# A change to a kernel

A Trainium2 kernel in Tile. Each change is traced through the code before it is run; then its result is given, and at the end why.

## The inputs

From the reference program:

~~~python
D_MODEL = 2048
BATCH = 1
SEQ = 512
DEPTH = 1
SGU_WIDTH = D_MODEL // 2
SGU_CHUNK = 128
SGU_GROUPS = 8
SGU_GROUP_DIM = SGU_WIDTH // SGU_GROUPS
HY_WIDTH = D_MODEL // 2
HY_ORDER = 2
HY_SHORT = 3
HY_EMB = 33
HY_BANDS = (HY_EMB - 1) // 2
HY_FILTER_HIDDEN = 64
HY_DIRS = 2
HY_DECAY_TARGET = 1e-2
HY_FAST_DECAY = 0.3
HY_SLOW_DECAY = 1.5
HY_FILTER_INIT_SCALE = 0.05
N_BRANCHES = 2
D_FF = 4 * D_MODEL
IN_WIDTH = 2 * SGU_WIDTH + (HY_ORDER + 1) * HY_WIDTH + N_BRANCHES * D_MODEL
N_MOD = 6
DEEPNORM_ALPHA = (2.0 * DEPTH) ** 0.25
DEEPNORM_BETA = (8.0 * DEPTH) ** -0.25
LN_EPS = 1e-5
kernel_name = "hybrid_gmlp_hyena_deepnorm_adaln_block"
~~~

The reference program's inputs, by name, type and shape:

~~~text
x: float32 [1, 512, 2048]
c: float32 [1, 2048]
w_ada: float32 [1, 2048, 12288]
b_ada: float32 [1, 12288]
w_in: float32 [1, 2048, 9216]
b_in: float32 [1, 9216]
sgu_ln_g: float32 [1, 1024]
sgu_ln_b: float32 [1, 1024]
sgu_w: float32 [1, 8, 128, 128]
sgu_b: float32 [1, 8, 128]
hy_conv_w: float32 [1, 3, 3072]
hy_conv_b: float32 [1, 3072]
hy_w1: float32 [1, 33, 64]
hy_b1: float32 [1, 64]
hy_w2: float32 [1, 64, 64]
hy_b2: float32 [1, 64]
hy_freq: float32 [1, 64]
hy_w3: float32 [1, 64, 4096]
hy_skip: float32 [1, 2, 1024]
w_branch_a: float32 [1, 1024, 2048]
w_branch_b: float32 [1, 1024, 2048]
w_o: float32 [1, 2048, 2048]
b_o: float32 [1, 2048]
ln1_g: float32 [1, 2048]
ln1_b: float32 [1, 2048]
w_m1: float32 [1, 2048, 8192]
b_m1: float32 [1, 8192]
w_m2: float32 [1, 8192, 2048]
b_m2: float32 [1, 2048]
ln2_g: float32 [1, 2048]
ln2_b: float32 [1, 2048]
~~~

## The kernel

This version passes the check below. Parts that the changes do not touch are left out, as marked.

~~~python
import math
from contextlib import ExitStack
import numpy as np
import concourse.bass as bass
import concourse.tile as tile
from concourse import mybir
from concourse._compat import with_exitstack
from concourse.masks import make_identity
F32 = mybir.dt.float32
F32R = mybir.dt.float32r
AF = mybir.ActivationFunctionType
OP = mybir.AluOpType
PSUM = bass.MemoryType.PSUM
DRAM = bass.MemoryType.DRAM
P = 128
D = 2048
L = 512
KC = D // P
W = 1024
FF = 8192
SLAB = 8
NSLAB = FF // (SLAB * P)
# ... lines 23 to 25 left out
ALPHA = 2.0 ** 0.25
N2 = 2 * L
TWO_PI = 2.0 * math.pi
C1 = 6.28125
C2 = float(np.float32(np.round((TWO_PI - C1) * 2.0 ** 21) / 2.0 ** 21))
C3 = float(np.float32(TWO_PI - C1 - C2))
MAGIC = 1.5 * 2.0 ** 23
@with_exitstack
def block_kernel(ctx: ExitStack, tc: tile.TileContext, t):
    nc = tc.nc
    const = ctx.enter_context(tc.tile_pool(name="const", bufs=1))
    heap = ctx.enter_context(tc.tile_pool(name="heap", bufs=39))
    actp = ctx.enter_context(tc.tile_pool(name="actp", bufs=KC))
    wts = ctx.enter_context(tc.tile_pool(name="wts", bufs=3))
    small = ctx.enter_context(tc.tile_pool(name="small", bufs=2))
    dram = ctx.enter_context(tc.tile_pool(name="dram", bufs=1, space=DRAM))
    psum = ctx.enter_context(tc.tile_pool(name="psum", bufs=8, space=PSUM))
    ALL = slice(0, L)
    HALVES = slice(0, L // 2), slice(L // 2, L)
    def slot(name, dt=F32):
        return heap.tile([P, 512], dt, name=name, tag="slot")
    def slot_pair(name):
        return slot(name + "h", F32R), slot(name + "l", F32R)
    def act_pair(kc):
        both = actp.tile([P, 1024], F32R, name=f"act{kc}", tag="act")
        return both[:, 0:512], both[:, 512:1024]
    def bank(name):
        return psum.tile([P, 512], F32, name=name, tag="bank")
    def f32(ap):
        return ap.bitcast(F32)
    def load(dst, src):
        nc.sync.dma_start(dst, src)
        return dst
    def split(src, hi, lo):
        nc.scalar.copy(hi, src)
        nc.vector.tensor_tensor(lo, src, f32(hi), op=OP.subtract)
    def blocks():
        w_in, w_o, w1, w2 = t["w_in"], t["w_o"], t["w_m1"], t["w_m2"]
        for kp in range(8):
            for cg in (4, 5):
                yield w_in, cg, kp
        def groups():
            for cg in (6, 7, 8, 9, 14):
                yield w_in, cg
            for cg in range(4):
                if cg < 3:
                    yield w_in, 15 + cg
                yield t["w_b"], cg
            for cg in (2, 3, 10, 0, 1):
                yield w_in, cg
            for cg in range(4):
                yield t["w_a"], cg
                if cg < 3:
                    yield w_in, 11 + cg
            for cg in (0, 1, 2, 3, 2, 3):
# ... lines 81 to 87 stand in the diff
        for w, cg in groups():
            for kp in range(w.shape[1]):
                yield w, cg, kp
    class Weights:
        def __init__(self):
            self.blocks = blocks()
            self.raw, self.ready, self.kept, self.used = [], [], {}, set()
            self.ahead, self.done = 1, False
        def load(self):
            w, cg, kp = next(self.blocks, (None, 0, 0))
            if w is None:
                self.done = True
                return
            raw = wts.tile([P, 1024], F32, name="wraw", tag="wraw")
# ... lines 102 to 114 stand in the diff
                self.ready.append((hi, lo, what))
                self.load()
# ... lines 117 to 165 stand in the diff
                background.pop(0)()
            yield
    def dense(*args, **kw):
        out = []
        for _ in dense_steps(out, *args, **kw):
            pass
        return out
    def rstd_of(var):
        ve, sd, y, q, r = (small.tile(list(var.shape), F32, name=f"rs{k}", tag=f"rs{k}") for k in range(5))
        nc.vector.tensor_scalar(ve, var, 0.0, LN_EPS, op0=OP.max, op1=OP.add)
        nc.scalar.activation(sd, ve, AF.Sqrt)
        nc.vector.reciprocal(y, sd)
        nc.vector.tensor_mul(q, y, y)
        nc.vector.tensor_mul(q, q, ve)
        nc.vector.tensor_scalar(q, q, -0.5, 1.5, op0=OP.mult, op1=OP.add)
        nc.vector.tensor_mul(r, y, q)
        return r
    def cload(name, shape):
        return load(const.tile(list(shape), F32, name="c_" + name), t[name])
    hw1 = cload("hw1", (EMB, HID))
    featT = load(slot("featT")[:EMB], t["featT"])
    hcol = cload("hcol", (HID, 3))
    hw2 = cload("hw2", (HID, HID))
    bada = cload("bada", (P, 6, KC))
    cond = const.tile([P, D], F32, name="cond")
    for h in range(4):
        c_ = slice(512 * h, 512 * (h + 1))
        load(cond[:, c_], t["c"][:, c_].broadcast_to([P, 512]))
    ident = const.tile([P, P], F32, name="ident")
# ... lines 195 to 202 stand in the diff
        def __init__(self, order, room=lambda: 0):
            self.order, self.raw, self.room = [(m, kc, h) for m, kc in order for h in range(2)], [], room
        def load(self):
            early = sum(r[0] for r in self.raw)
            more = early < min(self.room(), 8)
            if self.order and (more or len(self.raw) - early < 3):
                m, kc, h = self.order.pop(0)
                if more:
                    raw = actp.tile([P, 1024], F32, name="araw", tag="act")
                else:
                    raw = wts.tile([P, 1024], F32, name="araw", tag="araw")
                load(raw, t["ada"][m, kc, h])
                self.raw.append((more, raw, m, kc, h))
        def step(self):
            _, raw, m, kc, h = self.raw.pop(0)
            nc.vector.scalar_tensor_tensor(raw, raw, 1.0, cond[:, 1024 * h:1024 * (h + 1)], op0=OP.mult,
                                           op1=OP.mult, accum_out=dots[:, m, kc, h:h + 1])
            if len(self.raw) < 8:
                self.load()
    def mod_sum(m, kc):
# ... lines 223 to 228 stand in the diff
        def __init__(self, w, x, hid, out):
            self.out = out[:HID]
            ps = bank("flt")
            nc.tensor.matmul(ps[:HID], w, x, start=True, stop=True)
            nc.scalar.activation(self.out, ps[:HID], AF.Identity, bias=hfb[:, hid:hid + 1], scale=hcol[:, 2:3])
        def finish(self):
            s, k = self.out, slot("sine_k")[:HID]
            nc.vector.tensor_scalar(k, s, 1.0 / TWO_PI, MAGIC, op0=OP.mult, op1=OP.add)
            nc.vector.tensor_scalar(k, k, -MAGIC, None, op0=OP.add)
            for c in (C1, C2, C3):
                nc.vector.scalar_tensor_tensor(s, k, -c, s, op0=OP.mult, op1=OP.add)
            nc.vector.tensor_scalar(s, s, math.pi, -math.pi, op0=OP.min, op1=OP.max)
            nc.scalar.activation(s, s, AF.Sin)
            return s
    def table(name, tiles):
        out = [load(slot(name), t[name][i]) for i in range(tiles)]
        def columns(k):
            return out[k // 4][:, k % 4 * P:(k % 4 + 1) * P]
        return columns
    class Forward:
        def __init__(self, src, cs):
            self.src, self.cs = src, cs
        def minus(self, out, a, b):
            if self.cs:
                nc.vector.scalar_tensor_tensor(out, a, -1.0, b, op0=OP.mult, op1=OP.add)
            else:
                nc.vector.tensor_tensor(out, a, b, op=OP.subtract)
        def even(self):
            ee = bank("f_ee")
            nc.tensor.matmul(ee, fc(4 * self.cs), self.src[0], start=True, stop=True)
            self.e0, self.ea = slot("bf_e0"), slot("bf_ea")
            nc.scalar.copy(self.e0, ee)
            self.eo = bank("f_eo")
            nc.tensor.matmul(self.eo, fc(4 * self.cs + 1), self.src[2], start=True, stop=True)
        def odd(self):
            self.o = []
            for cols in ((2, 3), (6, 8)) if self.cs == 0 else ((6, 7), (2, 9)):
                o = bank("f_o")
                for i, k in enumerate(cols):
                    nc.tensor.matmul(o, fc(k), self.src[2 * i + 1], start=(i == 0), stop=(i == 1))
                self.o.append(o)
        def sums(self, tiles):
            nc.vector.tensor_tensor(self.ea, self.e0, self.eo, op=OP.add)
            self.minus(self.e0, self.e0, self.eo)
            for half, e in enumerate((self.ea, self.e0)):
                o = self.o[half]
                nc.vector.tensor_tensor(tiles[half], e, o, op=OP.add)
                self.minus(tiles[2 + half], e, o)
    PARTS = [(o, hf, cs) for o, hf in ((1, 1), (1, 0), (0, 0), (0, 1)) for cs in range(2)]
    class Filters:
        def __init__(self):
            self.one = Sine(hw1, featT, 0, slot("sine"))
            self.a2 = slot("sine")
            nc.gpsimd.memset(self.a2[HID:], 0.0)
            nc.gpsimd.memset(self.a2[HID:HID + 1, 0:1], 1.0)
            self.src, self.raw, self.stores, self.kept, self.win = [], [], [], {}, []
        def middle(self):
            self.two = Sine(hw2, self.one.finish(), 1, self.a2)
        def ready(self):
            self.two.finish()
            self.a2 = self.a2.rearrange("h (p k) -> h k p", k=4)
        def fetch(self, n):
            o, hf, cs = PARTS[n]
            if cs == 0:
                w = [slot("w3") for _ in range(2)]
                for d in range(2):
                    load(w[d][:HID], t["w3"][o, hf, d])
                both = slot("w3p")
                load(both[HID:HID + 1], t["skip"][o, hf:hf + 1])
                self.raw.append((w, both))
            if n in (0, 2):
                for i in (2, 3) if hf else (0, 1):
                    self.win.append(load(actp.tile([P, 1024], F32, name="win", tag="act"), t["win"][i]))
        def mixed(self, n):
            if n % 2 == 0:
                self.w, self.sum = self.raw.pop(0)
                wf, wb = (w[:HID] for w in self.w)
                nc.gpsimd.tensor_tensor(self.sum[:HID], wf, wb, op=OP.add)
                nc.gpsimd.tensor_tensor(wf, wf, wb, op=OP.subtract)
        def taps(self, n):
            hf, cs = PARTS[n][1:]
            k, w = (HID, self.w[0]) if cs else (HID + 1, self.sum)
            src = []
            for cl in range(4):
                ps = bank("flt")
                nc.tensor.matmul(ps, self.a2[:k, cl, :], w[:k], start=True, stop=True)
                x = slot("flt")
# ... lines 316 to 338 left out
    def first_input(kc, xt):
        mod_sum(slice(0, 2), kc)
        hi, lo = act_pair(kc)
        sc, sh = mod[:, 1, kc:kc + 1], mod[:, 0, kc:kc + 1]
        nc.scalar.activation(hi, xt, AF.Identity, bias=sh, scale=sc)
        nc.scalar.activation(xt, xt, AF.Identity, bias=sh, scale=sc)
        nc.gpsimd.tensor_tensor(lo, xt, f32(hi), op=OP.subtract)
# ... lines 346 to 362 left out
    for s_, c_ in zip(silu, quarters):
        nc.scalar.activation(s_, c_, AF.Sigmoid)
    ada = Modulation(((m, kc) for kc in range(KC) for m in range(2)), lambda: KC - 2 - len(h1) - (4 if flt.win else 0))
    for _ in range(3):
# ... lines 367 to 369 left out
    for s_, c_ in zip(silu, quarters):
        nc.vector.tensor_tensor(c_, c_, s_, op=OP.mult)
# ... lines 372 to 380 left out
        for _ in range(4):
# ... lines 382 to 385 left out
    for _ in range(5):
# ... lines 387 to 390 left out
    for n in range(8):
# ... lines 392 to 399 left out
        sums = flt.transform(n)
# ... lines 401 to 411 left out
    weights.ahead = 2
# ... lines 413 to 415 left out
    for kp in range(8):
# ... lines 417 to 433 left out
        ps = bank("tr")
# ... lines 435 to 439 left out
    class Conv:
        def __init__(self, o, hf):
            self.o, self.hf, self.u, self.c, self.s, self.k = o, hf, [], [], [], []
# ... lines 443 to 465 left out
        def times(self, i):
            ck, sk = self.k[i]
            c_, s_, x = self.c[i], self.s[i], slot("prod")
# ... lines 469 to 474 left out
        def fold(self, part):
            def both(a, b):
# ... lines 477 to 496 left out
        ps = bank("inv")
        for cs in range(2):
            nc.tensor.matmul(ps, ic(4 * cs + COLUMN[cl]), y[cl][cs], start=(cs == 0), stop=(cs == 1))
        nc.vector.tensor_tensor(gate, ps, gate, op=OP.mult)
# ... lines 501 to 504 left out
        ps = bank("inv2")
# ... lines 506 to 514 left out
    def do(f, *args):
        return lambda: f(*args)
# ... lines 517 to 523 left out
    def between(conv):
# ... lines 525 to 532 left out
    def merged(*parts):
        out = {}
        for p_ in parts:
            for k, v in p_.items():
                out.setdefault(k, []).extend(v)
        return out
# ... lines 539 to 542 left out
    def last(conv):
# ... lines 544 to 552 left out
    def gate(branch, cg, stages=None):
        ps = dense(t["w_in"], 10 + 4 * branch + cg, 8, h1, stages=stages)
# ... lines 555 to 561 left out
    gates = [gate(1, 0, merged(last(c2[1]), back(c2[0], x20, 2)))]
    for _ in range(3):
        ada.load()
    background.extend([ada.step] * 96 + [lambda: (ada.step(), ada.step())] * 16)
    mix = []
    for cg in range(4):
        if cg < 3:
            gates.append(gate(1, cg + 1, back(c2[1], x21, 1) if cg == 0 else None))
        sg = gates.pop(0)
        ps = dense(t["w_b"], cg, 4, Bp)
        for i in range(4):
            nc.vector.tensor_tensor(sg[i], sg[i], ps[i], op=OP.mult)
            mix.append(sg[i])
    zv = [[None, None] for _ in range(4)]
    mv = const.tile([P, 4, 2], F32, name="mv")
    st = const.tile([P, 4, 2, 6], F32, name="st")
    for hf in range(2):
        bb = load(slot("bvb"), t["b_v"][hf:hf + 1].broadcast_to([P, 512]))
        ps = dense(t["w_in"], 2 + hf, 8, h1, by_token=True)
        for i in range(4):
            zv[i][hf] = slot(f"zv{i}{hf}")
            nc.vector.tensor_tensor(zv[i][hf], ps[i], bb, op=OP.add)
        for i in range(4):
            nc.scalar.activation(zv[i][hf], zv[i][hf], AF.Gelu)
        for i in range(4):
            nc.vector.bn_stats(st[:, i, hf], zv[i][hf])
    def normed():
        for i in range(4):
            nc.vector.bn_aggr(mv[:, i], st[:, i])
        return rstd_of(mv[:, :, 1])
    def norm_rows(hf):
        return [load(slot("sln"), t[n][hf:hf + 1].broadcast_to([P, 512])) for n in ("sgu_g", "sgu_lb")]
    def norm(hf, i):
        (lg, lb), z = ln_rows[hf], zv[i][hf]
        nc.vector.tensor_scalar(z, z, mv[:, i, 0:1], rv[:, i:i + 1], op0=OP.subtract, op1=OP.mult)
        nc.vector.tensor_tensor(z, z, lg, op=OP.mult)
        nc.vector.tensor_tensor(z, z, lb, op=OP.add)
    def rows(hf):
        sgu_rows[hf] = load(slot("sw"), t["sgu_w"][hf]), load(slot("sb"), t["sgu_b"][hf:hf + 1].broadcast_to([P, 512]))
    def spatial(hf, k, out):
        sw, sb = sgu_rows[hf]
        s = slice(k * P, (k + 1) * P)
        ps = bank("mix")
        for i in range(4):
            nc.tensor.matmul(ps[:, i * P:(i + 1) * P], zv[i][hf][:, s], sw[:, s], start=True, stop=True)
        m_ = slot("mixed")
        nc.vector.tensor_tensor(m_.rearrange("c (n q) -> c n q", n=4), ps.rearrange("c (n q) -> c n q", n=4),
                                sb[:, None, s].to_broadcast([P, 4, P]), op=OP.add)
        out.append(m_)
    Ap = []
    mixed = [], []
    sgu_rows = [None, None]
    rv = normed()
    ln_rows = [norm_rows(hf) for hf in range(2)]
    stages = {1 + i: [do(norm, 0, i)] for i in range(4)}
    stages.update({5: [do(norm, 1, 0)], 6: [do(norm, 1, 1), do(rows, 0)], 7: [do(norm, 1, 2), do(norm, 1, 3)]})
    sg = gate(0, 0, stages)
    for hf in range(2):
        stages = {k: [do(spatial, k // 3, i, mixed[k // 3]) for i in (2 * (k % 3) - 2, 2 * (k % 3) - 1)]
                  for k in (1, 2, 4, 5)} if hf == 0 else {}
        if hf == 0:
            stages[3] = [do(rows, 1)]
        ps = dense(t["w_in"], hf, 8, h1, stages=stages)
        for i in range(4):
            u, n = slot("u"), 4 * hf + i
            nc.scalar.activation(u, ps[i], AF.Gelu, bias=bin_c[:, n:n + 1], scale=1.0)
            nc.vector.tensor_tensor(mixed[hf][i], mixed[hf][i], u, op=OP.mult)
        for u in mixed[hf]:
            Ap.append(slot_pair("A"))
            split(u, *Ap[-1])
    mp = []
    def parts(kc):
        hi, lo = act_pair(kc)
        split(mix[kc], hi, lo)
        mp.append((hi, lo))
    for cg in range(4):
        if cg:
            sg = gate(0, cg)
        ps = dense(t["w_a"], cg, 4, Ap,
                   stages={k: [do(parts, 3 * k + j) for j in range(3)] for k in range(4)} if cg == 3 else None)
        for i in range(4):
            m_ = mix[4 * cg + i]
            nc.vector.tensor_tensor(sg[i], sg[i], ps[i], op=OP.mult)
            nc.vector.tensor_tensor(m_, m_, sg[i], op=OP.add)
    assert not background
    for m in (2, 4, 3, 5):
# ... lines 648 to 828 stand in the diff
        f = []
        if s:
# ... lines 831 to 868 stand in the diff
        return math.pi * (((2 * k[None, :] + 1) * (4 * p + cl)[:, None]) % (2 * N2)) / N2
    cols = [fn(angles(cl)) for fn in (np.cos, np.sin) for cl in (0, 2, 1, 3)]
    fwd = np.zeros((3, 128, 512), np.float32)
    inv = np.zeros((2, 128, 512), np.float32)
    for i, m in enumerate(cols + [-cols[7], -cols[3]]):
        fwd[i // 4, :, i % 4 * 128:(i % 4 + 1) * 128] = m
        if i < 8:
            inv[i // 4, :, i % 4 * 128:(i % 4 + 1) * 128] = m.T / L
    return fwd, inv
def _features():
    f = np.float32
    tt = np.linspace(0.0, 1.0, L).astype(f)[:, None]
    omega = f(2.0 * math.pi) * np.arange(L, dtype=f)[:, None] / f(L)
    bands = np.linspace(1e-4, (EMB - 1) // 2 - 1, (EMB - 1) // 2).astype(f)[None, :]
    arg = (bands * omega).astype(f)
    feats = np.concatenate([tt, np.cos(arg), -np.sin(arg)], axis=-1).astype(f)
    lo, hi = math.log(1e-2) / 1.5, math.log(1e-2) / 0.3
    deltas = np.abs(np.linspace(lo, hi, W)).astype(f)[None, :]
    win = np.exp((-tt * deltas).astype(f)).astype(f)
    return np.ascontiguousarray(feats.T), win
def _blocks(w, pairs_last=True):
    k, n = w.shape
    a = w.reshape(k // 256, 2, 128, n // 512, 512).transpose(3, 0, 2, 1, 4)
    return np.ascontiguousarray(a).reshape(n // 512, k // 256, 128, 1024)
def _layout(x, c, w_ada, b_ada, w_in, b_in, sgu_ln_g, sgu_ln_b, sgu_w, sgu_b,
            hy_conv_w, hy_conv_b, hy_w1, hy_b1, hy_w2, hy_b2, hy_freq, hy_w3, hy_skip,
            w_branch_a, w_branch_b, w_o, b_o, ln1_g, ln1_b,
            w_m1, b_m1, w_m2, b_m2, ln2_g, ln2_b):
    con = np.ascontiguousarray
    col = lambda v: con(v.reshape(-1, 128).T)
    feats, win = _features()
    fwd, inv = _transforms()
    a = {}
    a["c"] = con(c)
    a["featT"], a["fwd"], a["inv"] = feats, fwd, inv
    a["win"] = con(win.reshape(128, 2, 2, 2, 512).transpose(3, 1, 0, 2, 4)).reshape(4, 128, 1024)
    a["hw1"], a["hw2"] = con(hy_w1[0]), con(hy_w2[0])
    a["hcol"] = con(np.stack([hy_b1[0], hy_b2[0], hy_freq[0]], axis=1))
    a["w3"] = con(hy_w3[0].reshape(HID, 2, 2, 2, 512).transpose(2, 3, 1, 0, 4))
    a["skip"] = con(hy_skip[0].reshape(2, 2, 512))
    a["xT"] = con(x[0].T).reshape(KC, 128, L)
    a["ada"] = con(w_ada[0].T.reshape(6, KC, 128, 2, 1024).transpose(0, 1, 3, 2, 4))
    a["bada"] = con(b_ada[0].reshape(6, KC, 128).transpose(2, 0, 1))
    a["w_in"] = _blocks(w_in[0])
    a["bin"] = col(b_in[0])
    a["b_v"] = con(b_in[0][W:2 * W]).reshape(2, 512)
    cw = np.concatenate([hy_conv_w[0], hy_conv_b[0][None]], axis=0)
    a["hcw"] = con(cw.reshape(4, 24, 128).transpose(2, 1, 0))
    a["sgu_g"], a["sgu_lb"] = con(sgu_ln_g[0]).reshape(2, 512), con(sgu_ln_b[0]).reshape(2, 512)
# ... lines 918 to 925 stand in the diff
    return a
def kernel(**inputs):
    import concourse.bacc as _bacc
    from concourse.bass_utils import run_bass_kernel_spmd as _run
    arrays = _layout(**{k: np.asarray(v) for k, v in inputs.items()})
    nc = _bacc.Bacc("TRN2", target_bir_lowering=False, num_devices=1)
    t, feed = {}, {}
# ... lines 933 to 941 stand in the diff
~~~

## The check

Each version is built for the chip and then run in the instruction-level simulator with its race detector on. The run must end, and the outputs must be finite and agree with the reference within bounds. A version can fail by a data race, a semaphore race, a deadlock, NaN or inf, wrong values, a read of memory that it has not written, or a refusal by the build. The simulator fills memory that was never written with NaN and refuses most reads of bytes that still belong to an earlier tile. Tile gives a tile its slot at its first write; tiles of one tag take their slots in the order in which the code first writes them, while other ready work may be reordered; a deadlock over slots is found when the kernel is built. The race detector takes semaphore waits and drains, with what follows from them, as order. Queue order serves between TensorE's matmuls and transposes, except in the row-tile case below; on another engine it does not order a compute instruction's write after an earlier compute instruction's read, whatever the distance. It also counts as data races, when nothing orders them, two engines on one PSUM bank and 32-partition quadrant, reads included; two matmuls from different row tiles of one tiling mode into one bank and quadrant; and two Pool instructions in which different Q7 cores both read or both write the same 16 partitions, the cores being counted from each operand's start partition. A wait on an engine's compute instruction covers its earlier compute instructions. Most reads of SBUF or PSUM bytes last written under another tensor's name are refused, padding included.

## Change 1, to the kernel above

~~~diff
--- before.py
+++ after.py
@@ -81,7 +81,7 @@
                 yield w_o, cg
             for s in range(NSLAB):
                 n = SLAB // 4
-                for cg in range(n) if s else (0, 1, 0, 1):
+                for cg in range(n) if s else (0, 0, 1):
                     yield w1, s * n + cg
                 for cg in (0, 1, 2, 3):
                     yield w2, s * 4 + cg
@@ -102,13 +102,20 @@
             load(raw, w[cg, kp])
             self.raw.append((raw, (w.name, cg, kp)))
         def tiles(self, what):
-            if what[0] == t["w_m2"].name and what[1] >= NSLAB * 4 - 2:
+            if self.keeps(what):
                 both = [actp.tile([P, 1024], F32R, name="wkeep", tag="act") for _ in range(2)]
                 self.kept[what] = both
                 return both
             return [wts.tile([P, 1024], F32R, name=n, tag=n) for n in ("whi", "wlo")]
+        def keeps(self, what):
+            return what[0] == t["w_m2"].name and what[1] >= NSLAB * 4 - 2
         def prepare(self):
-            while self.raw and len(self.ready) <= self.ahead:
+            for _ in range(4):
+                if not self.raw:
+                    return
+                ring = sum(not self.keeps(r[2]) for r in self.ready)
+                if ring > self.ahead and not self.keeps(self.raw[0][1]):
+                    return
                 raw, what = self.raw.pop(0)
                 hi, lo = self.tiles(what)
                 split(raw, hi, lo)
@@ -117,49 +124,34 @@
         def take(self, w, cg, kp):
             if (w.name, cg, kp) in self.used:
                 return self.kept[w.name, cg, kp]
-            self.prepare()
+            if not self.done or self.raw:
+                self.prepare()
             hi, lo, what = self.ready.pop(0)
             self.used.update(k for k in self.kept if k == what)
             assert what == (w.name, cg, kp), (what, w.name, cg, kp)
             return hi, lo
     weights = Weights()
     background = []
-    def dense_steps(out, w, cg, pairs, act, tok=ALL, by_token=False, stages=None, tail=None):
+    def dense_steps(out, w, cg, pairs, act, tok=ALL, by_token=False, stages=None):
         n = tok.stop - tok.start
         full = [bank(f"d{i}") for i in range(4)]
         out.extend(b[:, :n] for b in full)
-        def products(i, kp, hi, lo):
+        for kp in range(pairs):
+            hi, lo = weights.take(w, cg, kp)
             for j in range(2):
                 kc = 2 * kp + j
                 ah, al = act[kc]
                 first, last = kc == 0, kc == 2 * pairs - 1
-                if by_token:
-                    s = slice(i * P, (i + 1) * P)
-                    c = slice(512 * j, 512 * (j + 1))
-                    terms = (ah[:, s], hi[:, c]), (ah[:, s], lo[:, c]), (al[:, s], hi[:, c])
-                else:
-                    s = slice(512 * j + i * P, 512 * j + (i + 1) * P)
-                    terms = (hi[:, s], ah[:, tok]), (hi[:, s], al[:, tok]), (lo[:, s], ah[:, tok])
-                for m, (a, b) in enumerate(terms):
-                    nc.tensor.matmul(out[i], a, b, start=first and m == 0, stop=last and m == 2)
-                if not tail or kp < pairs - 2:
-                    yield
-        kept = []
-        for kp in range(pairs):
-            hi, lo = weights.take(w, cg, kp)
-            if tail and kp >= pairs - 2:
-                kept.append((kp, hi, lo))
-                if len(kept) == 2:
-                    for i in range(4):
-                        for k_ in kept:
-                            for _ in products(i, *k_):
-                                pass
-                        tail(i, out[i])
-            else:
-                live = [products(i, kp, hi, lo) for i in range(4)]
-                for _ in range(2):
-                    for g in live:
-                        next(g)
+                for i in range(4):
+                    if by_token:
+                        s = slice(i * P, (i + 1) * P)
+                        c = slice(512 * j, 512 * (j + 1))
+                        terms = (ah[:, s], hi[:, c]), (ah[:, s], lo[:, c]), (al[:, s], hi[:, c])
+                    else:
+                        s = slice(512 * j + i * P, 512 * j + (i + 1) * P)
+                        terms = (hi[:, s], ah[:, tok]), (hi[:, s], al[:, tok]), (lo[:, s], ah[:, tok])
+                    for m, (a, b) in enumerate(terms):
+                        nc.tensor.matmul(out[i], a, b, start=first and m == 0, stop=last and m == 2)
             for f in (stages or {}).get(kp, ()):
                 f()
             if background:
@@ -195,8 +187,6 @@
     make_identity(nc, ident)
     inv_d = const.tile([P, 1], F32, name="inv_d")
     nc.vector.memset(inv_d, 1.0 / D)
-    mean4 = const.tile([P, P], F32, name="mean4")
-    nc.vector.memset(mean4, 1.0 / 512.0)
     dots = const.tile([P, 6, KC, 2], F32, name="dots")
     mod = const.tile([P, 6, KC], F32, name="mod")
     class Modulation:
@@ -223,6 +213,7 @@
         nc.vector.tensor_tensor(mod[:, m, kc], dots[:, m, kc, 0], dots[:, m, kc, 1], op=OP.add)
         nc.vector.tensor_tensor(mod[:, m, kc], mod[:, m, kc], bada[:, m, kc], op=OP.add)
     spec = dram.tile([2, 2, 4, 2, P, 512], F32, name="spec")
+    grow = dram.tile([2, D], F32, name="grow")
     hfb = const.tile([HID, 2], F32, name="hfb")
     nc.vector.tensor_scalar(hfb, hcol[:, 0:2], hcol[:, 2:3], None, op0=OP.mult)
     class Sine:
@@ -648,181 +639,154 @@
         mod_sum(m, slice(0, KC))
     for kc in range(12, KC):
         parts(kc)
-    class Norm:
-        def __init__(self):
-            self.s, self.s2, self.shift = slot("ln_s"), slot("ln_s2"), slot("ln_k")
-            self.rs, self.mr = slot("ln_r"), slot("ln_m")
-            self.rest = []
-        def first(self, chunks):
-            tot = slot("ln_t")
-            nc.vector.tensor_tensor(tot, chunks[0], chunks[1], op=OP.add)
-            for c_ in chunks[2:]:
-                nc.vector.tensor_tensor(tot, tot, c_, op=OP.add)
-            ps = bank("ln_shift")
-            nc.tensor.matmul(ps, mean4, tot, start=True, stop=True)
-            nc.scalar.copy(self.shift, ps)
-        def shifted(self, c_, eng=nc.vector):
-            eng.tensor_tensor(c_, c_, self.shift, op=OP.subtract)
-        def add(self, chunks, fresh=False, tok=ALL):
-            s, s2 = self.s[:, tok], self.s2[:, tok]
-            sq = []
-            for c_ in chunks:
-                sq.append(s2 if fresh and not sq else slot("ln_sq")[:, tok])
-                nc.scalar.activation(sq[-1], c_, AF.Square)
-            for i, c_ in enumerate(chunks):
-                if fresh and i == 0:
-                    nc.gpsimd.tensor_copy(s, c_)
-                else:
-                    nc.gpsimd.tensor_tensor(s, s, c_, op=OP.add)
-                    nc.vector.tensor_tensor(s2, s2, sq[i], op=OP.add)
-        def add_one(self, c_, tok):
-            sq = slot("ln_sq")[:, tok]
-            nc.scalar.activation(sq, c_, AF.Square)
-            nc.gpsimd.tensor_tensor(self.s[:, tok], self.s[:, tok], c_, op=OP.add)
-            self.catch_up(tok)
-            self.rest.append(sq)
-        def catch_up(self, tok):
-            for sq in self.rest:
-                nc.vector.tensor_tensor(self.s2[:, tok], self.s2[:, tok], sq, op=OP.add)
-            self.rest = []
-        def sums(self, tok):
-            ps = bank("ln_ps")
-            for k, acc in enumerate((self.s, self.s2)):
-                for i in range(2):
-                    c0 = tok.start + i * P
-                    nc.tensor.matmul(ps[:, 2 * k + i:2 * k + i + 1], acc[:, c0:c0 + P], inv_d, start=True, stop=True)
-            v, m = (small.tile([P, 2], F32, name=f"ln_{k}", tag=f"ln_{k}") for k in "vm")
-            nc.vector.tensor_copy(m, ps[:, 0:2])
-            nc.vector.tensor_mul(v, m, m)
-            nc.vector.tensor_tensor(v, ps[:, 2:4], v, op=OP.subtract)
-            r = rstd_of(v)
-            nc.vector.scalar_tensor_tensor(m, m, -1.0, r, op0=OP.mult, op1=OP.mult)
-            self.cols = r, m
-        def spread(self, tok):
-            ps = bank("ln_b")
-            for k, src in enumerate(self.cols):
-                for i in range(2):
-                    c0 = (2 * k + i) * P
-                    nc.tensor.matmul(ps[:, c0:c0 + P], src[:, i:i + 1].to_broadcast([P, P]), ident,
-                                     start=True, stop=True)
-            nc.scalar.copy(self.rs[:, tok], ps[:, 0:256])
-            nc.scalar.copy(self.mr[:, tok], ps[:, 256:512])
-        def scale(self, x, tok):
-            nc.vector.tensor_tensor(x, x, self.rs[:, tok], op=OP.mult)
-        def move(self, x, tok, eng):
-            eng.tensor_tensor(x, x, self.mr[:, tok], op=OP.add)
     warm = small.tile([P, 1], F32, name="warm", tag="warm")
     nc.scalar.activation(warm, inv_d, AF.Sqrt)
-    cols = cload("cols", (P, 6, KC))
+    cols = cload("cols", (P, 2, KC))
     bm1 = cload("bm1", (P, FF // P))
-    b_o, ln1_g, ln1_b, b_m2, ln2_g, ln2_b = (cols[:, i] for i in range(6))
-    lnc = const.tile([P, 5, KC], F32, name="lnc")
-    gbo, a2, s2, ag, ab = (lnc[:, i] for i in range(5))
-    g1, sc2, sh2, g2 = mod[:, 2], mod[:, 4], mod[:, 3], mod[:, 5]
-    nc.vector.tensor_mul(gbo, g1, b_o)
+    ln1_g, ln1_b = (cols[:, i] for i in range(2))
+    lnc = const.tile([P, 2, KC], F32, name="lnc")
+    a2, s2 = (lnc[:, i] for i in range(2))
+    sc2, sh2 = mod[:, 4], mod[:, 3]
     nc.vector.tensor_mul(a2, ln1_g, sc2)
     nc.vector.tensor_mul(s2, ln1_b, sc2)
     nc.vector.tensor_tensor(s2, s2, sh2, op=OP.add)
-    nc.vector.tensor_scalar(ag, ln1_g, ALPHA, None, op0=OP.mult)
-    nc.vector.tensor_mul(ab, g2, b_m2)
-    nc.vector.scalar_tensor_tensor(ab, ln1_b, ALPHA, ab, op0=OP.mult, op1=OP.add)
-    r1 = []
-    ln1 = Norm()
-    def residual_load(cg):
-        r1.extend(load(slot("xr"), t["xT"][n]) for n in range(4 * cg, 4 * cg + 4))
-    def residual(n):
-        nc.scalar.activation(r1[n], r1[n], AF.Identity, bias=gbo[:, n:n + 1], scale=ALPHA)
-    def gated(ps, gate_, n, tok):
-        x = r1[n][:, tok]
-        nc.vector.scalar_tensor_tensor(x, ps, gate_[:, n:n + 1], x, op0=OP.mult, op1=OP.add)
-        return x
-    def add_to(ln, ps, gate_, cg, count, tok=ALL):
-        xs = [gated(ps[i], gate_, 4 * cg + i, tok) for i in range(4)]
-        if count:
-            ln.add(xs, tok=tok)
-    def add_late(ln, gate_, cg, tok):
-        def late(i, ps):
-            ln.add_one(gated(ps, gate_, 4 * cg + i, tok), tok)
-            if i == 3:
-                ln.catch_up(tok)
-        return late
-    def first_group(ln):
-        ln.first(r1[:4])
-        for x in r1[:4]:
-            ln.shifted(x)
-        ln.add(r1[:4], True)
+    TILES = range(4)
+    COLS = [slice(512 * c, 512 * (c + 1)) for c in range(4)]
+    def gate_rows():
+        both = small.tile([P, 2, KC], F32, name="gcols", tag="gcols")
+        nc.scalar.copy(both[:, 0], mod[:, 2])
+        nc.scalar.copy(both[:, 1], mod[:, 5])
+        ps = bank("gT")
+        nc.tensor.transpose(ps[:2 * KC, :P], both.rearrange("p g k -> p (g k)"), ident)
+        rows_ = slot("gT")
+        nc.scalar.copy(rows_[:2 * KC, :P], ps[:2 * KC, :P])
+        for i in range(2):
+            nc.sync.dma_start(grow[i].rearrange("(k p) -> k p", p=P), rows_[i * KC:(i + 1) * KC, :P])
+    def row(src, name="row"):
+        return load(slot(name), src.broadcast_to([P, 512]))
+    gate_rows()
+    g1_row = [wts.tile([P, 1024], F32, name="g1row", tag="araw") for _ in range(2)]
+    for i, g in enumerate(g1_row):
+        load(g, grow[0:1, 1024 * i:1024 * (i + 1)].broadcast_to([P, 1024]))
+    load(cond, grow[1:2].broadcast_to([P, D]))
+    g1_row = [g1_row[c // 2][:, c % 2 * 512:(c % 2 + 1) * 512] for c in range(4)]
+    g2_row = [cond[:, s] for s in COLS]
+    r = [[None] * 4 for _ in TILES]
+    st1 = const.tile([P, 4, 4, 6], F32, name="st1")
+    st2 = const.tile([P, 4, 4, 6], F32, name="st2")
+    def residual(c):
+        gb = row(t["rows"][0:1, COLS[c]])
+        nc.gpsimd.tensor_scalar(gb, gb, 1.0 / ALPHA, None, op0=OP.mult)
+        nc.gpsimd.tensor_tensor(gb, gb, g1_row[c], op=OP.mult)
+        for i in TILES:
+            r[i][c] = load(slot("r"), t["x"][i][:, COLS[c]])
+            nc.gpsimd.tensor_tensor(r[i][c], r[i][c], gb, op=OP.add)
+    def token_dense(w, cg, pairs, act, tiles=TILES, stages=None):
+        out = {i: bank("t") for i in tiles}
+        for kp in range(pairs):
+            hi, lo = weights.take(w, cg, kp)
+            for j in range(2):
+                kc = 2 * kp + j
+                ah, al = act[kc]
+                c = slice(512 * j, 512 * (j + 1))
+                for i in tiles:
+                    s = slice(i * P, (i + 1) * P)
+                    for m, (a, b) in enumerate(((ah[:, s], hi[:, c]), (ah[:, s], lo[:, c]), (al[:, s], hi[:, c]))):
+                        nc.tensor.matmul(out[i], a, b, start=kc == 0 and m == 0, stop=kc == 2 * pairs - 1 and m == 2)
+            for f in (stages or {}).get(kp, ()):
+                f()
+        return out
+    def gated_1(ps, c, tiles=TILES):
+        for i in tiles:
+            x = slot("gated")
+            nc.vector.tensor_tensor(x, ps[i], g1_row[c], op=OP.mult)
+            nc.vector.scalar_tensor_tensor(r[i][c], r[i][c], ALPHA, x, op0=OP.mult, op1=OP.add)
+            nc.vector.bn_stats(st1[:, i, c], r[i][c])
+    def gated_2(ps, c, tiles=TILES, stats=False):
+        for i in tiles:
+            x = slot("gated")
+            nc.vector.tensor_tensor(x, ps[i], g2_row[c], op=OP.mult)
+            nc.vector.tensor_tensor(r[i][c], r[i][c], x, op=OP.add)
+            if stats:
+                nc.vector.bn_stats(st2[:, i, c], r[i][c])
+    def moments(st, tiles):
+        m = small.tile([P, len(tiles), 2], F32, name="moments", tag="moments")
+        for k, i in enumerate(tiles):
+            nc.vector.bn_aggr(m[:, k], st[:, i])
+        return m[:, :, 0], rstd_of(m[:, :, 1])
     h2 = []
-    def normal_1(k, tok):
-        ln1.scale(r1[k][:, tok], tok)
-        ln1.move(r1[k][:, tok], tok, nc.gpsimd)
-    def second_input(k, tok, between=None):
-        if k == len(h2):
-            h2.append(act_pair(k))
-        x = r1[k][:, tok]
-        hi, lo = (h[:, tok] for h in h2[k])
-        h = slot("h2")[:, tok]
-        nc.gpsimd.tensor_scalar(h, x, a2[:, k:k + 1], s2[:, k:k + 1], op0=OP.mult, op1=OP.add)
-        nc.scalar.activation(hi, x, AF.Identity, bias=s2[:, k:k + 1], scale=a2[:, k:k + 1])
-        if between is not None:
-            normal_1(between, tok)
-        nc.vector.tensor_tensor(lo, h, f32(hi), op=OP.subtract)
-    def normal_both(k, tok):
-        if k < 2:
-            normal_1(k, tok)
-        else:
-            second_input(k - 2, tok, k if k < KC else None)
-    def spread_over(step, tok, first, k0=0, k1=KC, n=2):
-        return {first + i // n: [do(step, k0 + j, tok) for j in range(i, min(i + n, k1 - k0))]
-                for i in range(0, min(k1 - k0, n * (8 - first)), n)}
-    def prepare(cg, k):
-        return {k: [do(residual, 4 * cg + i) for i in range(4)],
-                k + 1: [do(ln1.shifted, r1[4 * cg + i]) for i in range(4)] if cg else []}
+    def normal_1(mom, tiles, c):
+        for k, i in enumerate(tiles):
+            nc.vector.tensor_scalar(r[i][c], r[i][c], mom[0][0][:, k:k + 1], mom[0][1][:, k:k + 1],
+                                    op0=OP.subtract, op1=OP.mult)
+    def second_input(tiles, kc):
+        ps = bank("h2T")
+        for k in range(2):
+            for j, i in enumerate(tiles):
+                s = slice((kc + k) % 4 * P, ((kc + k) % 4 + 1) * P)
+                nc.tensor.transpose(ps[:, (2 * k + j) * P:(2 * k + j + 1) * P], r[i][kc // 4][:, s], ident)
+        tok = slice(tiles[0] * P, (tiles[-1] + 1) * P)
+        h = slot("h2")
+        for k in range(2):
+            if kc + k == len(h2):
+                h2.append(act_pair(kc + k))
+            hi = h2[kc + k][0][:, tok]
+            x, hx = ps[:, 256 * k:256 * (k + 1)], h[:, 256 * k:256 * (k + 1)]
+            nc.scalar.activation(hi, x, AF.Identity, bias=s2[:, kc + k:kc + k + 1], scale=a2[:, kc + k:kc + k + 1])
+            nc.vector.tensor_scalar(hx, x, a2[:, kc + k:kc + k + 1], s2[:, kc + k:kc + k + 1], op0=OP.mult, op1=OP.add)
+        for k in range(2):
+            hi, lo = (x[:, tok] for x in h2[kc + k])
+            nc.vector.tensor_tensor(lo, h[:, 256 * k:256 * (k + 1)], f32(hi), op=OP.subtract)
+    def skip_path(c):
+        g, b, m = (row(t["rows"][k:k + 1, COLS[c]]) for k in (1, 2, 3))
+        nc.gpsimd.tensor_tensor(m, m, g2_row[c], op=OP.mult)
+        nc.vector.scalar_tensor_tensor(b, b, ALPHA, m, op0=OP.mult, op1=OP.add)
+        for i in TILES:
+            nc.vector.scalar_tensor_tensor(r[i][c], r[i][c], ALPHA, g, op0=OP.mult, op1=OP.mult)
+            nc.vector.tensor_tensor(r[i][c], r[i][c], b, op=OP.add)
     w_o = t["w_o"]
-    residual_load(0)
-    add_to(ln1, dense(w_o, 0, 8, mp, stages=merged(prepare(0, 4), {5: [do(residual_load, 1)]})), g1, 0, False)
-    add_to(ln1, dense(w_o, 1, 8, mp, stages=merged(
-        {1: [do(first_group, ln1)]}, prepare(1, 2), {5: [do(residual_load, 2)]})), g1, 1, True)
+    early, late = (0, 1), (2, 3)
     tok_0, tok_1 = HALVES
-    for tok in HALVES:
-        for cg in (2, 3):
+    mom = {early: [], late: []}
+    def norm_stages(tiles, first):
+        out = {first: [lambda: mom[tiles].append(moments(st1, tiles)), do(normal_1, mom[tiles], tiles, 0)]}
+        for k in range(1, 4):
+            out.setdefault(first + k, []).append(do(normal_1, mom[tiles], tiles, k))
+        return out
+    residual(0)
+    gated_1(token_dense(w_o, 0, 8, mp, stages={2: [do(residual, 1)]}), 0)
+    gated_1(token_dense(w_o, 1, 8, mp, stages={2: [do(residual, 2)], 5: [do(residual, 3)]}), 1)
+    for tiles in (early, late):
+        for c in (2, 3):
             stages = {}
-            if tok is tok_0:
-                stages = prepare(cg, 2)
-                if cg == 2:
-                    stages[5] = [do(residual_load, 3)]
-            elif cg == 2:
-                stages = merged({1: [do(ln1.sums, tok_0)], 2: [do(ln1.spread, tok_0)]},
-                                spread_over(normal_1, tok_0, 3, n=4))
-            else:
-                stages = spread_over(second_input, tok_0, 1)
-            add_to(ln1, dense(w_o, cg, 8, mp, tok, stages=stages), g1, cg, True, tok)
+            if tiles is late:
+                stages = norm_stages(early, 1) if c == 2 else {}
+                ks = range(0, 6, 2) if c == 2 else range(6, KC, 2)
+                for n, kc in enumerate(ks):
+                    stages.setdefault(5 + n if c == 2 else 1 + n, []).append(do(second_input, early, kc))
+            gated_1(token_dense(w_o, c, 8, mp, tiles, stages), c, tiles)
     def hidden(ps, n0, f, tok=ALL):
         for i in range(4):
             n = n0 + i
             if len(f) <= i + n0 % SLAB:
                 f.append(slot_pair("f"))
             fh, fl = (x[:, tok] for x in f[i + n0 % SLAB])
-            r = slot("relu")[:, tok]
-            nc.scalar.activation(r, ps[i], AF.Relu, bias=bm1[:, n:n + 1], scale=1.0)
-            nc.scalar.activation(fh, r, AF.Square)
-            nc.vector.tensor_tensor(r, r, r, op=OP.mult)
-            nc.vector.tensor_tensor(fl, r, f32(fh), op=OP.subtract)
-    def skip_path(k, _):
-        nc.gpsimd.tensor_scalar(r1[k], r1[k], ag[:, k:k + 1], ab[:, k:k + 1], op0=OP.mult, op1=OP.add)
-    pairs = []
-    def normal_2(k, tok):
-        if k < KC:
-            ln2.scale(r1[k][:, tok], tok)
-        if 0 <= k - 1 < KC:
-            ln2.move(r1[k - 1][:, tok], tok, nc.vector if k % 3 == 0 else nc.gpsimd)
-        if k >= 2:
-            n = k - 2
-            if n % 2 == 0:
-                pairs.append(slot("out").rearrange("p (k t) -> p k t", k=2))
-            x = r1[n][:, tok]
-            nc.scalar.activation(pairs[-1][:, n % 2], x, AF.Identity, bias=ln2_b[:, n:n + 1], scale=ln2_g[:, n:n + 1])
-            if n % 2:
-                nc.sync.dma_start(t["out"][n // 2][:, :, tok], pairs[-1])
+            x = slot("relu")[:, tok]
+            nc.scalar.activation(x, ps[i], AF.Relu, bias=bm1[:, n:n + 1], scale=1.0)
+            nc.scalar.activation(fh, x, AF.Square)
+            nc.vector.tensor_tensor(x, x, x, op=OP.mult)
+            nc.vector.tensor_tensor(fl, x, f32(fh), op=OP.subtract)
+    def last_norm(i, spread):
+        mean, rstd = moments(st2, (i,))
+        shift = small.tile([P, 1], F32, name="shift", tag="shift")
+        nc.vector.scalar_tensor_tensor(shift, mean, -1.0, rstd, op0=OP.mult, op1=OP.mult)
+        for c in range(4):
+            x = r[i][c]
+            nc.scalar.activation(x, x, AF.Identity, bias=shift, scale=rstd)
+            nc.vector.tensor_tensor(x, x, ln2_g[c], op=OP.mult)
+            eng = nc.gpsimd if c in spread else nc.vector
+            eng.tensor_tensor(x, x, ln2_b[c], op=OP.add)
+            nc.sync.dma_start(t["out"][i][:, COLS[c]], x)
     w1, w2 = t["w_m1"], t["w_m2"]
     n1 = SLAB // 4
     for s in range(NSLAB):
@@ -831,38 +795,27 @@
             for cg in range(n1):
                 hidden(dense(w1, s * n1 + cg, 8, h2), SLAB * s + 4 * cg, f)
         else:
-            plans = [merged({0: [do(second_input, k, tok_0) for k in (14, 15)], 1: [do(ln1.sums, tok_1)],
-                             2: [do(ln1.spread, tok_1)]}, spread_over(normal_both, tok_1, 3, 0, 5, 1)),
-                     spread_over(normal_both, tok_1, 0, 5, 13, 1),
-                     spread_over(normal_both, tok_1, 0, 13, KC + 2, 1), spread_over(skip_path, None, 0)]
-            for i, stages in enumerate(plans):
-                hidden(dense(w1, i % 2, 8, h2, HALVES[i // 2], stages=stages), 4 * (i % 2), f, HALVES[i // 2])
+            stages = norm_stages(late, 0)
+            for n, kc in enumerate(range(0, KC, 2)):
+                stages.setdefault(3 + n // 2, []).append(do(second_input, late, kc))
+            hidden(dense(w1, 0, 8, h2, tok_0, stages=stages), 0, f, tok_0)
+            hidden(dense(w1, 0, 8, h2, tok_1), 0, f, tok_1)
+            hidden(dense(w1, 1, 8, h2, stages={2 * c: [do(skip_path, c)] for c in range(4)}), 4, f)
         if s < NSLAB - 1:
             for cg in range(4):
-                add_to(None, dense(w2, 4 * s + cg, SLAB // 2, f), g2, cg, False)
+                gated_2(token_dense(w2, 4 * s + cg, SLAB // 2, f), cg)
             continue
-        ln2 = Norm()
-        def part(cg, tok=ALL, stages=None):
-            if cg < 3 or tok is early:
-                add_to(ln2, dense(w2, 4 * s + cg, SLAB // 2, f, tok, stages=stages), g2, cg, cg > 0, tok)
-            else:
-                dense(w2, 4 * s + 3, SLAB // 2, f, tok, stages=stages, tail=add_late(ln2, g2, 3, tok))
-        def shift(cg, eng=nc.vector):
-            return [do(ln2.shifted, r1[n], eng) for n in range(4 * cg, 4 * cg + 4)]
-        def norm_early(a, b):
-            return [do(normal_2, k, early) for k in range(a, b)]
-        early, late = HALVES
-        part(0)
-        part(1, stages={1: [do(first_group, ln2)], 2: shift(1), 3: shift(2, nc.gpsimd)})
-        part(2, early, {0: shift(3, nc.gpsimd)})
-        part(3, early)
-        part(2, late, {0: [do(ln2.sums, early)], 1: [do(ln2.spread, early)] + norm_early(0, 3),
-                       2: norm_early(3, 7), 3: norm_early(7, 10)})
-        part(3, late, {0: norm_early(10, 14), 1: norm_early(14, KC + 2)})
-        ln2.sums(late)
-        ln2.spread(late)
-        for k in range(KC + 2):
-            normal_2(k, late)
+        gated_2(token_dense(w2, 4 * s, SLAB // 2, f), 0, stats=True)
+        ln2_g = [row(t["rows"][4:5, COLS[c]], "ln2") for c in range(4)]
+        ln2_b = [wts.tile([P, 1024], F32, name="ln2b", tag="araw") for _ in range(2)]
+        for i, g in enumerate(ln2_b):
+            load(g, t["rows"][5:6, 1024 * i:1024 * (i + 1)].broadcast_to([P, 1024]))
+        ln2_b = [ln2_b[c // 2][:, c % 2 * 512:(c % 2 + 1) * 512] for c in range(4)]
+        gated_2(token_dense(w2, 4 * s + 1, SLAB // 2, f), 1, stats=True)
+        for i in TILES:
+            for c in (2, 3):
+                gated_2(token_dense(w2, 4 * s + c, SLAB // 2, f, (i,)), c, (i,), stats=True)
+            last_norm(i, (0, 2) if i < 3 else (1,))
 def _transforms():
     k, p = np.arange(128), np.arange(128)
     def angles(cl):
@@ -918,8 +871,9 @@
     a["sgu_w"] = con(sgu_w[0].reshape(2, 4, 128, 128).transpose(0, 3, 1, 2)).reshape(2, 128, 512)
     a["sgu_b"] = con(sgu_b[0]).reshape(2, 512)
     a["w_a"], a["w_b"], a["w_o"] = _blocks(w_branch_a[0]), _blocks(w_branch_b[0]), _blocks(w_o[0])
-    vecs = np.stack([b_o[0], ln1_g[0], ln1_b[0], b_m2[0], ln2_g[0], ln2_b[0]])
-    a["cols"] = con(vecs.reshape(6, KC, 128).transpose(2, 0, 1))
+    a["cols"] = con(np.stack([ln1_g[0], ln1_b[0]]).reshape(2, KC, 128).transpose(2, 0, 1))
+    a["rows"] = con(np.stack([b_o[0], ln1_g[0], ln1_b[0], b_m2[0], ln2_g[0], ln2_b[0]]))
+    a["x"] = con(x[0]).reshape(4, 128, D)
     a["w_m1"], a["bm1"] = _blocks(w_m1[0]), col(b_m1[0])
     m2 = w_m2[0].reshape(NSLAB, SLAB // 2, 2, 128, 4, 512).transpose(0, 4, 1, 3, 2, 5)
     a["w_m2"] = con(m2).reshape(NSLAB * 4, SLAB // 2, 128, 1024)
@@ -933,9 +887,9 @@
     for name, a in arrays.items():
         feed[f"in_{name}"] = a
         t[name] = nc.dram_tensor(f"in_{name}", a.shape, mybir.dt.from_np(a.dtype), kind="ExternalInput").ap()
-    t["out"] = nc.dram_tensor("out_0", (KC // 2, 128, 2, L), F32, kind="ExternalOutput").ap()
+    t["out"] = nc.dram_tensor("out_0", (4, 128, D), F32, kind="ExternalOutput").ap()
     with tile.TileContext(nc) as tc:
         with tc.manual_schedule():
             block_kernel(tc, t)
     r = _run(nc, [feed], core_ids=[0])
-    return np.ascontiguousarray(np.asarray(r.results[0]["out_0"]).transpose(0, 2, 1, 3).reshape(D, L).T)[None]
+    return np.ascontiguousarray(np.asarray(r.results[0]["out_0"]).reshape(L, D))[None]
~~~

### Trace

1. Hunks in order.
- `groups()`: first slab yields `w1` groups `(0, 0, 1)` instead of `(0, 1, 0, 1)`.
- `tiles/keeps/prepare/take`: look-ahead over tags `wraw`, `whi`, `wlo`, and `act` for kept blocks.
- `dense_steps`: loses `tail`; same matmuls, `bank` tag.
- `mean4` goes; DRAM tile `grow` [2, 2048] comes.
- `Norm` goes; `gate_rows`, `row`, `residual`, `token_dense`, `gated_1/2`, `moments`, `normal_1`, `second_input`, `skip_path` come, using tags `slot`, `act`, `araw`, `bank`, `gcols`, `moments`. `cond` is overwritten with gate row 2.
- First slab plan and last slab plan are rewritten; `last_norm` added.
- Layout: `cols` (128, 2, 16), `rows` (6, 2048), `x` (4, 128, 2048), output (4, 128, 2048).

2. Does the weight order match its use? For `w_o` the order is 0, 1, 2, 3, 2, 3; the calls are 0, 1, then (2, 3) for `early` and (2, 3) for `late`. First slab: `dense(w1, 0, ..., tok_0)`, `dense(w1, 0, ..., tok_1)`, `dense(w1, 1, ...)`, that is 0, 0, 1. Last slab: groups 28 to 31 once each, then 30 and 31 return from `self.kept`. The assertion in `take` holds.

3. Can `prepare` overfill the rings? With `ahead` 2 a ring block is added only at `ring` ≤ 2, so three pairs are ready at most against `bufs=3`; block j+2 reuses the slot of block j−1, whose matmuls are already written. Near the end, at `take` of the sixth of the eight ring blocks (28 and 29), the four trips can prepare the last ring block and three kept ones. Kept tiles total 8 × 2 = 16 of tag `act`. The last reader of `h2` is the second `w1` group of the last slab, earlier in the code. That use fits.

4. Gate rows. `both` is [128, 2, 16]; the transpose puts [32, 128] in a bank; a copy takes it to `rows_[:32, :128]`; two DMAs write both rows of `grow` before the broadcast loads read them. `g1_row` takes two of three `araw` slots and `assert not background` stands before it. `cond`'s last product is earlier too, and Tile tracks the overwrite. All bytes read are written first.

5. Arithmetic. `residual` forms x + g1·b_o/ALPHA; `gated_1` multiplies by ALPHA and adds g1·ps: correct. `skip_path` gives ALPHA·ln1_g·r + ALPHA·ln1_b + g2·b_m2: correct. `last_norm` uses shift = −mean·rstd: correct. `bn_stats` on 512 columns and `bn_aggr` over four of them cover 2048 features. Pool operands are all SBUF; the DVE takes one PSUM input in each. These are legal.

6. Heap count, 39 slots: at the end `r` 16, `f` 16, `ln2_g` 4, and `gated` make 37 or slightly more in rotation. Fits. The SBUF change is small: −512 for `mean4`, −256 for `cols`, −192 for `lnc`, +768 for `st1`/`st2`, some hundred bytes in `small`.

7. Act pool during `w_o`. `actp` has `bufs=KC`, 16. `mp.append((hi, lo))` runs for 12 stages of `parts` and `for kc in range(12, KC): parts(kc)`: 16 pairs, each one `act` slot. All 16 slots belong to `mp`. The question is when `second_input` first writes `h2`.

8. For `late`, `c == 2`: `ks = range(0, 6, 2)`, at stages `5 + n`, that is 5, 6, 7. At stage 5, kc = 0: `h2.append(act_pair(0))`, then `nc.scalar.activation(hi, x, ...)`, a first write needing a seventeenth `act` slot. `mp[0]` is still read by the next call, `token_dense(w_o, 3, 8, mp, late, ...)`, at its kp = 0. So no `mp` tile can be released before matmuls written after this activation. The removed version wrote `second_input` only in the last `w_o` call from stage 1, after kp 0 and 1 had read `mp[0..3]` for the last time, two tiles per stage.

9. Would anything let the later matmuls go first? Take code order. The activation waits on ACT for an `act` slot. Behind it on ACT stand the `nc.scalar.copy(hi, src)` splits of later `w_o` blocks. Ready at stage 5 of group 2 (after taking kp 5) are kp 6 and kp 7; the block for group 3 kp 0 is split on taking kp 6, after the activation. Group 3 kp 0 therefore has no weights, its matmuls never run, `mp[0]` is never freed, and the activation never starts. That is a cycle: slot, activation, ACT queue, split, matmul, slot.

10. Could reordering open it? If a scheduler held back the blocked activation and let ACT copies pass, PSUM would allow it: three `h2T` banks, two for group 3, and the rest later still leave group 3 its banks. But the kernel is built under `tc.manual_schedule()`, which by its name keeps written order; its exact effect is not printed. ACT's queue is strict FIFO by the Trainium skill's TensorE page, so once issued in code order nothing passes the blocked activation.

11. The last `w_o` call worsens it: `range(6, KC, 2)` at stages 1 to 5 asks for `h2[6]` and `h2[7]` at stage 1, eight slots in all, when only `mp[0..3]` have had their last read.

12. Remaining places: first-slab `second_input` for `late` writes only token columns 256 to 511 while the running `dense` reads 0 to 255; `norm_stages(late, 0)` finishes chunk c at stage c, and the first transpose is at stage 3. No fault there.

13. Forecast: values, shapes and races hold up; the one fault is the `act` pool, overcommitted at `late`, `c == 2`, stage 5. In written order it is certain and would be met at build as a slot deadlock. The only doubt is whether the builder may move the blocked write later.

Verdict before the run: it deadlocks (chance of passing: 20 in 100).

### Result

The version deadlocked.

~~~text
DeadlockException: Deadlock detected!
Tile act0_8955 (needed by I-8956, InstActivation from kernel.py::735) is waiting for a slot of tag 'act' of pool 'actp' (bufs=16); all of that tag's slots are held by act0_7744, act10_7864, act11_7867, act12_7886, act13_7889, act14_7892, act15_7895, act1_7747, act2_7750, act3_7783, act4_7786, act5_7789, act6_7822, act7_7825, act8_7828, act9_7861.
Tile wraw_8967 (needed by I-8968, InstDMACopy from kernel.py::57) is waiting for a slot of tag 'wraw' (without tag= or offset=, a tile's tag is its name) of pool 'wts' (bufs=3); all of that tag's slots are held by wraw_8895, wraw_8915, wraw_8935.
If the tiles on a line above must be live at the same time, raise bufs= for their tag or give some of them another tag.
  line 891, in kernel: with tile.TileContext(nc) as tc:
~~~

## Trying a fix

Steps 8 and 9 found this: I-8956 at line 735 wants act0_8955 while act0_7744 to act15_7895, the `mp` pairs, fill all 16 `actp` slots; the `wraw_8967` line follows from it. Every `h2` pair must be first written after its `mp` pair's last read.

~~~diff
--- before.py
+++ after.py
@@ -761,8 +761,8 @@
             stages = {}
             if tiles is late:
-                stages = norm_stages(early, 1) if c == 2 else {}
-                ks = range(0, 6, 2) if c == 2 else range(6, KC, 2)
-                for n, kc in enumerate(ks):
-                    stages.setdefault(5 + n if c == 2 else 1 + n, []).append(do(second_input, early, kc))
+                if c == 2:
+                    stages = norm_stages(early, 1)
+                else:
+                    stages = {n: [do(second_input, early, 2 * n)] for n in range(KC // 2)}
             gated_1(token_dense(w_o, c, 8, mp, tiles, stages), c, tiles)
     def hidden(ps, n0, f, tok=ALL):
~~~

In the last `w_o` call, stage n follows the final matmuls on `mp[2n]` and `mp[2n+1]`, whose weights are already split, so the two slots that `second_input` takes there come free. All 16 `h2` pairs have their early columns before `w1` starts. One `h2T` bank per stage beside two output banks fits eight. The remaining risk is a race or a later slot cycle that the deadlock hid; none shows in the counts. Chance of passing: 80 in 100.

The patched version passed the check.

The run confirms the count: stage n takes two `act` slots after kp n frees two, with none spare, and the check found no race and no wrong value (not run on a chip). The cause's "must" is too strict: any two freed slots serve, not those of the same index. The patch cures the fault for the check. It moves the `second_input` work of c == 2, stages 5 to 7, into the last `w_o` call.

## Why change 1 failed

The rule is that a tile takes its slot at its first write, and first writes of one tag keep code order; it comes from the check's text. Where written order is kept, a full tag is safe only if the last reads that free a slot can run without anything queued behind the waiting write.

Before the change, `spread_over(second_input, tok_0, 1)` kept that order in the last `w_o` call: by stage s it had asked for 2s slots, while kp 0 to s had freed 2(s + 1).

On a chip. The build stops while the instructions are being ordered, so no program exists and nothing reaches a chip.

The trace in hindsight. Steps 7 to 9 decided it, and they hold on the point that carries the verdict. Two details are false: step 7's "12 stages of `parts`" are twelve calls over four stages, and step 8's "only in the last `w_o` call" leaves out pairs 14 and 15, which the removed version first wrote at stage 0 of the first `w1` call. Step 10 rested partly on a guess, that `tc.manual_schedule()` "by its name keeps written order"; the result settles only that this build did not move the blocked write past what frees a slot. Step 11's further shortage, eight slots wanted against four freed, was not reached in the failing run; the patched version lacks it, asking for four by stage 1. The races and values of steps 2 to 6 and 12 were not run on the failing version; the patched version passed them.

To carry over. When a change moves the first write of a tile to an earlier stage, count the slots of its tag already held there, and find in code order the last reader that must free one. If too few slots are free, and that reader, or anything it waits for, depends on the new first write or, where written order is kept, stands behind it on the same engine, the build can deadlock.
